# A change to a kernel

A Trainium2 kernel in Tile. Each change is traced through the code before it is run; then its result is given, and at the end why.

## The reference

~~~python
import math
import jax, jax.numpy as jnp
from jax import lax
import numpy as np
D_MODEL = 1024
BATCH = 1
SEQ = 512
DEPTH = 1
CONV_DIM = 1024
CONV_KERNEL = 31
N_HEADS = 8
QK_NOPE_DIM = 128
QK_ROPE_DIM = 64
V_HEAD_DIM = 128
Q_LORA_RANK = 384
KV_LORA_RANK = 256
ROPE_THETA = 10000.0
Q_BLOCK = 128
D_FF = 4 * D_MODEL
N_BRANCHES = 2
EPS = 1e-6
IN_WIDTHS = (2 * CONV_DIM, Q_LORA_RANK, KV_LORA_RANK, QK_ROPE_DIM, N_BRANCHES * D_MODEL)
IN_DIM = sum(IN_WIDTHS)
IN_SPLIT = tuple(int(v) for v in np.cumsum(IN_WIDTHS)[:-1])
kernel_name = "hybrid_conformer_mla_gated_block"
def rms_norm(x, g):
    xf = x.astype(jnp.float32)
    y = xf * lax.rsqrt(jnp.mean(xf * xf, axis=-1, keepdims=True) + EPS)
    return (y * g.astype(jnp.float32)).astype(x.dtype)
def layer_norm(x, g, b):
    xf = x.astype(jnp.float32)
    mu = jnp.mean(xf, axis=-1, keepdims=True)
    var = jnp.mean(jnp.square(xf - mu), axis=-1, keepdims=True)
    y = (xf - mu) * lax.rsqrt(var + EPS)
    return (y * g.astype(jnp.float32) + b.astype(jnp.float32)).astype(x.dtype)
def rope_tables(positions):
    inv_freq = 1.0 / (ROPE_THETA ** (jnp.arange(0, QK_ROPE_DIM, 2, dtype=jnp.float32) / QK_ROPE_DIM))
    ang = positions.astype(jnp.float32)[..., None] * inv_freq
    return jnp.cos(ang), jnp.sin(ang)
def apply_rope(t, cos, sin):
    t1, t2 = jnp.split(t, 2, axis=-1)
    cos = cos.astype(t.dtype)
    sin = sin.astype(t.dtype)
    return jnp.concatenate([t1 * cos - t2 * sin, t2 * cos + t1 * sin], axis=-1)
def causal_depthwise_conv(u, w, b):
    return lax.conv_general_dilated(
        u, w[:, None, :].astype(u.dtype), window_strides=(1,),
        padding=[(CONV_KERNEL - 1, 0)],
        dimension_numbers=("NWC", "WIO", "NWC"),
        feature_group_count=CONV_DIM) + b
def mla_attention(q_nope, q_rope, k_nope, k_rope, v):
    b, s, h, _ = q_nope.shape
    nb = s // Q_BLOCK
    scale = 1.0 / math.sqrt(QK_NOPE_DIM + QK_ROPE_DIM)
    qn = jnp.moveaxis(q_nope.reshape(b, nb, Q_BLOCK, h, QK_NOPE_DIM), 1, 0)
    qr = jnp.moveaxis(q_rope.reshape(b, nb, Q_BLOCK, h, QK_ROPE_DIM), 1, 0)
    k_idx = jnp.arange(s)
    def one_block(args):
        qn_b, qr_b, blk = args
        sc = (jnp.einsum("bqhd,bkhd->bhqk", qn_b, k_nope)
              + jnp.einsum("bqhr,bkr->bhqk", qr_b, k_rope)).astype(jnp.float32) * scale
        q_idx = blk * Q_BLOCK + jnp.arange(Q_BLOCK)
        causal = q_idx[:, None] >= k_idx[None, :]
        sc = jnp.where(causal[None, None], sc, -1e30)
        p = jax.nn.softmax(sc, axis=-1).astype(v.dtype)
        return jnp.einsum("bhqk,bkhd->bqhd", p, v)
    out = lax.map(one_block, (qn, qr, jnp.arange(nb)))
    return jnp.moveaxis(out, 0, 1).reshape(b, s, h * V_HEAD_DIM)
def token_mixer(h, cos, sin, w_in, conv_w, conv_b, conv_norm_g, conv_norm_b, w_conv_out,
                q_norm_g, w_uq, kv_norm_g, w_ukv, w_attn_out, w_out):
    b, s, _ = h.shape
    z = h @ w_in
    u_glu, q_lat, kv_lat, k_r, gate_logits = jnp.split(z, IN_SPLIT, axis=-1)
    ua, ub = jnp.split(u_glu, 2, axis=-1)
    u = ua * jax.nn.sigmoid(ub)
    u = causal_depthwise_conv(u, conv_w, conv_b)
    u = jax.nn.silu(layer_norm(u, conv_norm_g, conv_norm_b))
    y_a = u @ w_conv_out
    q = (rms_norm(q_lat, q_norm_g) @ w_uq).reshape(b, s, N_HEADS, QK_NOPE_DIM + QK_ROPE_DIM)
    q_nope, q_rope = jnp.split(q, [QK_NOPE_DIM], axis=-1)
    q_rope = apply_rope(q_rope, cos[:, :, None, :], sin[:, :, None, :])
    kv = (rms_norm(kv_lat, kv_norm_g) @ w_ukv).reshape(b, s, N_HEADS, QK_NOPE_DIM + V_HEAD_DIM)
    k_nope, v = jnp.split(kv, [QK_NOPE_DIM], axis=-1)
    k_rope = apply_rope(k_r, cos, sin)
    o = mla_attention(q_nope, q_rope, k_nope, k_rope, v)
    y_b = o @ w_attn_out
    g_a, g_b = jnp.split(jax.nn.sigmoid(gate_logits), N_BRANCHES, axis=-1)
    return (g_a * y_a + g_b * y_b) @ w_out
def setup_inputs(seed: int = 0) -> dict:
    key = jax.random.key(seed)
    ks = jax.random.split(key, 32)
    L = DEPTH
    def nrm(k, shape, fan_in, mult=1.0):
        return jax.random.normal(k, shape, jnp.float32) * (mult * fan_in ** -0.5)
    def gain(k, shape):
        return 1.0 + 0.05 * jax.random.normal(k, shape, jnp.float32)
    offsets = jax.random.randint(ks[2], (BATCH, 1), 0, 1024, dtype=jnp.int32)
    positions = offsets + jnp.arange(SEQ, dtype=jnp.int32)[None, :]
    return {
        "x": jax.random.normal(ks[0], (BATCH, SEQ, D_MODEL), jnp.float32),
        "c": jax.random.normal(ks[1], (BATCH, D_MODEL), jnp.float32),
        "positions": positions,
        "w_ada": nrm(ks[3], (L, D_MODEL, 6 * D_MODEL), D_MODEL, 0.2),
        "b_ada": 0.01 * jax.random.normal(ks[4], (L, 6 * D_MODEL), jnp.float32),
        "g_pre_mix": gain(ks[5], (L, D_MODEL)),
        "g_post_mix": gain(ks[6], (L, D_MODEL)),
        "g_pre_mlp": gain(ks[7], (L, D_MODEL)),
        "g_post_mlp": gain(ks[8], (L, D_MODEL)),
        "w_in": nrm(ks[9], (L, D_MODEL, IN_DIM), D_MODEL),
        "conv_w": nrm(ks[10], (L, CONV_KERNEL, CONV_DIM), CONV_KERNEL),
        "conv_b": 0.01 * jax.random.normal(ks[11], (L, CONV_DIM), jnp.float32),
        "conv_norm_g": gain(ks[12], (L, CONV_DIM)),
        "conv_norm_b": 0.01 * jax.random.normal(ks[13], (L, CONV_DIM), jnp.float32),
        "w_conv_out": nrm(ks[14], (L, CONV_DIM, D_MODEL), CONV_DIM),
        "q_norm_g": gain(ks[15], (L, Q_LORA_RANK)),
        "w_uq": nrm(ks[16], (L, Q_LORA_RANK, N_HEADS * (QK_NOPE_DIM + QK_ROPE_DIM)), Q_LORA_RANK),
        "kv_norm_g": gain(ks[17], (L, KV_LORA_RANK)),
        "w_ukv": nrm(ks[18], (L, KV_LORA_RANK, N_HEADS * (QK_NOPE_DIM + V_HEAD_DIM)), KV_LORA_RANK),
        "w_attn_out": nrm(ks[19], (L, N_HEADS * V_HEAD_DIM, D_MODEL), N_HEADS * V_HEAD_DIM),
        "w_out": nrm(ks[20], (L, D_MODEL, D_MODEL), D_MODEL),
        "w_mlp_in": nrm(ks[21], (L, D_MODEL, D_FF), D_MODEL),
        "w_mlp_out": nrm(ks[22], (L, D_FF, D_MODEL), D_FF),
    }
def reference(x, c, positions, w_ada, b_ada, g_pre_mix, g_post_mix, g_pre_mlp, g_post_mlp,
              w_in, conv_w, conv_b, conv_norm_g, conv_norm_b, w_conv_out,
              q_norm_g, w_uq, kv_norm_g, w_ukv, w_attn_out, w_out, w_mlp_in, w_mlp_out):
    cos, sin = rope_tables(positions)
    c_act = jax.nn.silu(c)
    for l in range(DEPTH):
        mod = c_act @ w_ada[l] + b_ada[l]
        shift1, scale1, gate1, shift2, scale2, gate2 = [m[:, None, :] for m in jnp.split(mod, 6, axis=-1)]
        h = rms_norm(x, g_pre_mix[l]) * (1.0 + scale1) + shift1
        y = token_mixer(h, cos, sin, w_in[l], conv_w[l], conv_b[l], conv_norm_g[l], conv_norm_b[l],
                        w_conv_out[l], q_norm_g[l], w_uq[l], kv_norm_g[l], w_ukv[l],
                        w_attn_out[l], w_out[l])
        x = x + gate1 * rms_norm(y, g_post_mix[l])
        h = rms_norm(x, g_pre_mlp[l]) * (1.0 + scale2) + shift2
        y = jnp.square(jax.nn.relu(h @ w_mlp_in[l])) @ w_mlp_out[l]
        x = x + gate2 * rms_norm(y, g_post_mlp[l])
    return x
_drawn_inputs = setup_inputs
def setup_inputs(seed=0):
    import zlib
    import numpy as np
    out = dict(_drawn_inputs(seed))
    spreads = {}
    factors = {'b_ada': 3.931,
     'g_pre_mix': 7.471,
     'g_post_mix': 8.0,
     'g_pre_mlp': 8.0,
     'g_post_mlp': 8.0,
     'conv_b': 58.298,
     'conv_norm_g': 8.0,
     'conv_norm_b': 64.0,
     'q_norm_g': 8.0,
     'kv_norm_g': 8.0}
    for name, (base, spread) in spreads.items():
        noise = np.random.default_rng([zlib.crc32(name.encode()), seed]).standard_normal(out[name].shape)
        drawn = base * np.exp(spread * noise) if base else spread * noise
        out[name] = __import__('jax').numpy.asarray(drawn.astype(out[name].dtype))
    for name, factor in factors.items():
        out[name] = (out[name] * factor).astype(out[name].dtype)
    return out
~~~

## The kernel

This version passes the check below. Parts that the changes do not touch are left out, as marked.

~~~python
import heapq
from contextlib import ExitStack
import numpy as np
import concourse.bass as bass
import concourse.tile as tile
from concourse import mybir
from concourse.masks import make_identity
from concourse._compat import with_exitstack
F32 = mybir.dt.float32
R32 = mybir.dt.float32r
I32 = mybir.dt.int32
AF = mybir.ActivationFunctionType
ALU = mybir.AluOpType
P = 128
T = 512
NT = T // P
D = 1024
KD = D // P
# ... lines 19 to 24 left out
FF = 4096
# ... lines 26 to 28 left out
C_QL = 2048
C_R2 = 2560
C_GA = 2752
C_GB = 3776
F_WORDS = 22400
R_WORDS = 28000
PUMPS = (6, 10, 7, 6, 5)
CONV_DVE = ((0, 1), (2, 3), (4, 5), (6, 7))
XDVE = (1, 3, 5, 7)
# ... lines 38 to 44 stand in the diff
SLOW = 4000.0
ADAS = (1, 1, 0, 4)
KGRP = ((2,), (3,), (4,), (5,), (6,), (7,))
HX, HA, HG, HC = 1.2e5, 1e5, 3e3, 1.1e5
class Arena:
    G = 8
    GRID = 64
    TOP = 384
    SLACK = 1500.0
    def __init__(self, tensor, words, past=None, replay=None):
# ... lines 55 to 57 left out
        self.owner = [None] * self.n
# ... lines 59 to 71 left out
    def alloc(self, words):
        n = -(-words // self.G)
        i = len(self.places)
        fr = self.freed
        want, gone = self.past[i] if self.past else (0.0, 0.0)
        if self.replay:
            at = self.replay[i]
        else:
            best, at = None, None
            for places in self.candidates(n):
                if at is not None:
                    break
                for j in places:
                    w = fr[j:j + n]
                    if None in w:
                        continue
                    key = max(w)
                    if self.past:
                        key = max(key + self.SLACK - want, 0.0)
                    if best is None or key < best:
                        best, at = key, j
                        if key == 0:
                            break
            if at is None:
                raise MemoryError(f"arena full: {words} words asked, {fr.count(None) * self.G} used of {self.n * self.G}")
        for j in range(at, at + n):
            fr[j] = None
            self.owner[j] = i
        self.places.append(at)
        self.gone.append(gone)
        return (at * self.G, words, n, i)
    def free(self, *bufs):
        for b in bufs:
            self.clock += 1
            o = b[0] // self.G
            t = self.gone[b[3]] if self.past else self.clock
            for j in range(o, o + b[2]):
                assert self.freed[j] is None
                self.freed[j] = t
    def v(self, b, pat=None, **kw):
        a = self.t[:, b[0]:b[0] + b[1]]
        return a.rearrange(pat, **kw) if pat else a
class Banks:
    def __init__(self, tensor, past=None, replay=None):
        self.t = tensor
        self.freed = {b: 0.0 for b in range(8)}
        self.owner = [None] * 8
# ... lines 119 to 121 left out
    def alloc(self):
        i = len(self.places)
        b = self.replay[i] if self.replay else min(self.freed, key=lambda q: self.freed[q])
        del self.freed[b]
        self.owner[b] = i
        self.places.append(b)
        return b
    def free(self, *bs):
        for b in bs:
            assert b not in self.freed
            self.clock += 1
            self.freed[b] = self.past[self.owner[b]][1] if self.past else self.clock
    def v(self, b, n=512, pat=None, **kw):
        a = self.t[:, b, :n]
        return a.rearrange(pat, **kw) if pat else a
class Op:
    __slots__ = ("i", "eng", "fn", "a", "k", "cost", "post", "deps", "succ", "dead", "t0", "t1", "ndep", "ready", "dma", "rank", "hurry", "bufs", "raw")
class Planner:
    NAMES = ("pe", "act", "dve", "pool", "sp")
    def __init__(self, nc, spaces):
        self.spaces = spaces
        self.real = dict(pe=nc.tensor, act=nc.scalar, dve=nc.vector, pool=nc.gpsimd, sp=nc.sync)
# ... lines 144 to 148 left out
        self.after = None
# ... lines 150 to 158 left out
    def region(ap):
        t = ap.tensor
        dims = [list(d) for d in ap.ap]
        name = t.name.split("_bitcast")[0]
        row = dims[0][0]
        if row == 0 or len(t.shape) < 2 or "dram" in name or "spill" in name:
            return name, range(ap.offset, ap.offset + 1)
        if name.startswith("rows"):
# ... lines 167 to 173 stand in the diff
        dims = [list(d) for d in ap.ap]
        if ap.tensor.name.split("_bitcast")[0].endswith("arena") or dims[0][0] == 0:
            dims = dims[1:]
        n = 1
        for s, c in reversed(dims):
            if s != n:
                break
            n *= c
        return 4 * n
    @staticmethod
    def free_size(ap):
        n = 1
        for _, c in ap.ap[1:]:
            n *= c
        return n
# ... lines 189 to 195 stand in the diff
                return 0.85 * n + 1, 190.0
            if ins[0].dtype == F32:
                return (213.0 if n == 1 else max(53.5, n / 2.4 + 2) * 4), 190.0
            return max(109.0, n / 2.4 + 13.3), 190.0
        scalars = sum(isinstance(v, bass.AP) and self.free_size(v) == 1 for v in ins) if n > 1 else 0
        if eng == "act":
            t = 0.833 * n + (51 if psum else 93) + 93 * scalars + (900 if AF.Sin in self.args else 0)
# ... lines 203 to 205 left out
        if eng == "dve":
            if fn in ("tensor_copy", "tensor_scalar"):
                return (1.04 if psum else 0.52) * n + 68 + 61 * scalars, 150.0
# ... lines 209 to 213 left out
        return (460.0 if ALU.pow in self.args else 160.0) + 1.0 * n, 150.0
    def record(self, eng, fn, a, k):
# ... lines 216 to 219 left out
        if "out" in names:
            outs.append(names.pop("out"))
        else:
            outs.append(aps.pop(0))
        if fn == "tensor_tensor_reduce":
            outs.append(aps.pop())
        if isinstance(names.get("accum_out"), bass.AP):
            outs.append(names.pop("accum_out"))
        ins = aps + [v for v in names.values() if isinstance(v, bass.AP)]
        o = Op()
        o.i, o.eng, o.fn, o.a, o.k = len(self.ops), eng, fn, a, k
        o.succ, o.dma, o.rank, o.hurry = [], None, len(self.ops) - self.boost, self.hurry
        o.cost, o.post = self.cost(eng, fn, outs, ins, k)
        o.post += self.slack if eng == "pool" else 0.0
        if fn == "dma_start":
            b = 4
# ... lines 236 to 242 stand in the diff
        o.bufs = set()
# ... lines 244 to 250 stand in the diff
                if u in lw:
                    deps.add(lw[u])
        o.raw = set(deps)
        for nm, units in wr:
            lw, rs = self.last_w.setdefault(nm, {}), self.reads.setdefault(nm, {})
            for u in units:
                if u in lw:
                    deps.add(lw[u])
                if u in rs:
                    deps.update(rs[u])
        for nm, units in rd:
            rs = self.reads[nm]
            for u in units:
                rs.setdefault(u, []).append(o.i)
        for nm, units in wr:
            lw, rs = self.last_w[nm], self.reads[nm]
            for u in units:
# ... lines 268 to 270 left out
        if self.after is not None:
            deps.add(self.after)
        o.deps = deps
        for d in deps:
            self.ops[d].succ.append(o.i)
        self.ops.append(o)
    def plan(self):
        ops = self.ops
        pe_t = 0.0
        big = sum(o.cost for o in ops if o.eng == "pe") + TAIL
        for o in ops:
            o.dead = big
            if o.eng == "pe":
                pe_t += o.cost
                o.dead = pe_t
        for o in reversed(ops):
            lat = o.post + (2.0 * o.dma if o.dma else 0.0)
# ... lines 288 to 291 left out
        free = {e: 0.0 for e in self.NAMES}
# ... lines 293 to 295 left out
        def key(o):
            return (o.rank, o.i) if o.eng == "pe" else (o.dead - o.hurry, o.i)
# ... lines 298 to 303 left out
        while len(order) < len(ops):
            while future and future[0][0] <= now:
                o = ops[heapq.heappop(future)[1]]
                heapq.heappush(heaps[o.eng], (key(o), o.i))
            for e in self.NAMES:
                if free[e] <= now and heaps[e]:
# ... lines 310 to 312 left out
                    if o.dma:
                        st = max(now + 1100.0, dma_free)
                        dma_free = st + o.dma
                        o.t1 = dma_free + 1100.0
                        landed.append(o.t1)
# ... lines 318 to 320 left out
                    order.append(o)
                    for s in o.succ:
                        q = ops[s]
                        q.ndep -= 1
                        q.ready = max(q.ready, o.t1 if (q.eng != o.eng or o.dma) else free[e] if e == "pe" else max(free[e], o.t1 - 30))
# ... lines 326 to 328 left out
            if future:
                nxt.append(future[0][0])
# ... lines 331 to 336 left out
    def lives(self):
        res = {}
        for nm, a in self.spaces.items():
            first, last = [None] * len(a.places), [0.0] * len(a.places)
            for o in self.ops:
                for sp, i in o.bufs:
                    if sp == nm:
                        end = o.t1 if o.dma else o.t0 + o.cost
                        last[i] = max(last[i], end)
                        if first[i] is None:
                            first[i] = min(o.t0, self.ready(o))
            res[nm] = [(f or 0.0, e) for f, e in zip(first, last)]
        return res
    def ready(self, o):
        t = max([self.ops[d].t1 for d in o.raw], default=0.0)
        return max(t, o.dead - LEAD) if o.dma else t
    def issue(self):
        order = self.plan()
        for o in order:
            getattr(self.real[o.eng], o.fn)(*o.a, **o.k)
        return order
@with_exitstack
def tile_hybrid_block(
# ... lines 360 to 365 left out
    w_attn_out: bass.AP, w_out: bass.AP, w_mlp_in: bass.AP, w_mlp_out: bass.AP,
    out: bass.AP,
):
# ... lines 369 to 374 left out
    w_mlp_in, w_mlp_out = w_mlp_in[0], w_mlp_out[0]
    const = ctx.enter_context(tc.tile_pool(name="const", bufs=1))
    psp = ctx.enter_context(tc.tile_pool(name="psp", bufs=1, space=bass.MemoryType.PSUM))
    FT = const.tile([P, F_WORDS], F32, name="f_arena")
    RT = const.tile([P, R_WORDS], R32, name="r_arena")
    RTF = RT.bitcast(F32)
    PT = psp.tile([P, 8, 512], F32, name="psum")
    tiles = {}
    def tile_of(shape, dtype, name):
        if name not in tiles:
# ... lines 385 to 391 stand in the diff
    nc.gpsimd.memset(ones, 1.0)
    nhalf = const.tile([P, 8], F32, name="nhalf")
    nc.gpsimd.memset(nhalf, -0.5)
    epsc = const.tile([P, 1], F32, name="epsc")
    nc.gpsimd.memset(epsc, EPS)
    mask = const.tile([P, T], F32, name="mask")
    nc.gpsimd.memset(mask, 0.0)
# ... lines 399 to 401 left out
    nc.scalar.copy(onesr, ones)
    def emit(past, replay):
        fa = Arena(FT, F_WORDS, past.get("f_arena"), replay.get("f_arena"))
        ra = Arena(RT, R_WORDS, past.get("r_arena"), replay.get("r_arena"))
        pb = Banks(PT, past.get("psum"), replay.get("psum"))
        plan = Planner(nc, dict(f_arena=fa, r_arena=ra, psum=pb))
        pe, act, dve, pool, sp = (plan.engine(e) for e in Planner.NAMES)
# ... lines 409 to 411 left out
        def mm3(ps, L, Rr, first, last, **kw):
            pe.matmul(ps, lhsT=L[0], rhs=Rr[0], start=first, stop=False, **kw)
            pe.matmul(ps, lhsT=L[0], rhs=Rr[1], start=False, stop=False, **kw)
            pe.matmul(ps, lhsT=L[1], rhs=Rr[0], start=False, stop=last, **kw)
        def split(src, hb, lb, pat=None, **kw):
            act.copy(ra.v(hb, pat, **kw), src)
            dve.tensor_tensor(ra.v(lb, pat, **kw), src, rf(hb, pat, **kw), ALU.subtract)
        def pair(words):
            return ra.alloc(words), ra.alloc(words)
        def load(words, src, pat=None, **kw):
            b = fa.alloc(words)
            sp.dma_start(out=fa.v(b, pat, **kw), in_=src)
            return b
        class W:
            def __init__(self, src, a, b):
                self.a, self.b = a, b
                self.h, self.l = pair(a * b)
                act.copy(ra.v(self.h, "p (a b) -> p a b", a=a), src)
                dve.tensor_tensor(ra.v(self.l, "p (a b) -> p a b", a=a), src,
                                  rf(self.h, "p (a b) -> p a b", a=a), ALU.subtract)
# ... lines 432 to 436 left out
            def free(self):
                ra.free(self.h, self.l)
        def wunit(src, k0, c0, nk, nc_):
            wb = load(nk * nc_, src[k0 * P:(k0 + nk) * P, c0:c0 + nc_].rearrange("(k p) n -> p k n", p=P),
# ... lines 441 to 451 left out
        def rstd(o, ssq, scale, base=None):
            n = o.shape[1]
            act.activation(o, ssq, AF.Identity, scale=scale, bias=epsc[:, 0:1] if base is None else base)
            pool.tensor_tensor(o, o, nhalf[:, :n], ALU.pow)
        plan.hurry = HC
        c8 = tile_of([8, P], F32, "c8")
        sp.dma_start(out=c8, in_=c[0].rearrange("(a p) -> a p", p=P))
# ... lines 459 to 506 left out
        act.activation(tmp8, cT, AF.Tanh, scale=0.5)
# ... lines 508 to 628 left out
        plan.after = ada_end
        row_loads(1, ("gpl", g_pre_mlp), ("cb", conv_b), ("cng", conv_norm_g), ("cnb", conv_norm_b),
                  ("qg", q_norm_g), ("kvg", kv_norm_g))
        sp.dma_start(out=pos4, in_=positions[0].rearrange("(a p) -> a p", p=P))
        cwr = fa.alloc(2 * P)
        cw_rows = conv_w.rearrange("t (a p) -> (t a) p", p=P)
        for r0, r1, at in ((0, P, 0), (P, P + 112, 0), (P + 112, TAPS * KD, 112)):
            c0 = P if r0 else 0
            sp.dma_start(out=fa.v(cwr)[at:at + r1 - r0, c0:c0 + P], in_=cw_rows[r0:r1])
        plan.after = None
# ... lines 639 to 654 left out
        NR = DR // 2
# ... lines 656 to 721 left out
        def lat_gemm():
            NL = (QL + KL + DR) // 2
# ... lines 724 to 736 left out
            ws = [wunit(w_in, kh, C_QL + NL, 2, NL) for kh in range(0, KD, 2)]
# ... lines 738 to 750 left out
        def rope(o, src, t0, nt, nh):
            n = nt * nh * DR
            tb = fa.alloc(2 * n)
            A, B = (fa.v(tb)[:, i * n:(i + 1) * n] for i in range(2))
# ... lines 755 to 757 left out
            A, B = (O.rearrange("p (m s i) -> p m s i", s=2, i=NR) for O in (A, B))
# ... lines 759 to 761 left out
        def lat_norm():
            s = stat(4 * NT)
            for t in range(NT):
                j = ra.alloc(QL)
                act.activation(ra.v(j), fa.v(latF[t])[:, 0:QL], AF.Square, scale=float(QL ** -0.5), accum_out=s[:, 2 * t:2 * t + 1])
                act.activation(ra.v(j)[:, 0:KL], fa.v(latF[t])[:, QL:QL + KL], AF.Square, scale=float(KL ** -0.5),
                               accum_out=s[:, 2 * t + 1:2 * t + 2])
# ... lines 769 to 780 left out
            for f in range(5):
# ... lines 782 to 785 left out
                h_, l_ = pair(T)
# ... lines 787 to 798 left out
        def glu_tile(ct, s, n):
            bb = [pb.alloc() for _ in range(n)]
# ... lines 801 to 809 left out
        for ct in range(NB + 1, KD, 2):
            bb = [glu_tile(ct, s, 2) for s in (1, 0)]
# ... lines 812 to 817 left out
        plan.after = g1_end
# ... lines 819 to 822 left out
        plan.after = None
# ... lines 824 to 870 left out
        def v_pair(pr):
# ... lines 872 to 877 left out
            for tp in range(2):
                b = pb.alloc()
                for t2 in range(2):
                    t = tp * 2 + t2
                    o = pb.v(b)[:, t2 * 256:(t2 + 1) * 256].rearrange("p (h c) -> p h c", h=2)
                    for k in range(2):
                        L = lat(3 + k, t * P, P)
                        mm3(o, L, (wh[0][:, k, :, DN:], wh[1][:, k, :, DN:]), k == 0, k == 1)
                sl = slice(tp * 512, (tp + 1) * 512)
# ... lines 887 to 916 left out
        def scores(h):
            qh, ql, kh, kl = qkh[h]
            sm = []
            for i in range(NT):
                n = (i + 1) * P
                sl = slice(i * P, n)
# ... lines 923 to 940 left out
        def pv(h):
# ... lines 942 to 944 left out
            bs = (b0, b1, b2)
# ... lines 946 to 953 left out
            for bi, n in ((0, 512), (1, 512), (2, 256)):
# ... lines 955 to 958 left out
                else:
                    h_, l_ = pair(n)
# ... lines 961 to 981 left out
            h_, l_ = pair(T)
# ... lines 983 to 1028 left out
        def feat_gemm(wsrc, c0, rhs, evac, pumped=0, groups=(2, 2, 2, 2)):
            ct = 0
            for n in groups:
                bs = [pb.alloc() for _ in range(n)]
# ... lines 1033 to 1089 left out
        def layer_norm():
# ... lines 1091 to 1109 left out
            for t in range(NT):
                sl = slice(t * P, (t + 1) * P)
# ... lines 1112 to 1116 left out
            for ct in range(KD):
# ... lines 1118 to 1124 left out
                hl = pair(T)
# ... lines 1126 to 1141 left out
        def co_evac(ct, b):
# ... lines 1143 to 1145 left out
            hl = pair(T)
# ... lines 1147 to 1151 left out
        for hl in vT:
            ra.free(*hl)
        def gate_row(part, gp, factor):
            acc = ada_acc[part]
            G, bb = fa.alloc(D), fa.alloc(D)
            sp.dma_start(out=fa.v(bb), in_=b_ada[:, part * D:(part + 1) * D].broadcast_to([P, D]))
            sp.dma_start(out=fa.v(G), in_=gp.broadcast_to([P, D]))
            hl = pair(D)
            split(fa.v(acc), *hl)
            for hf in range(2):
                sl = slice(hf * 512, (hf + 1) * 512)
# ... lines 1163 to 1171 left out
        def late_mod():
            G1 = gate_row(2, g_post_mix, 0.5)
            for part in (3, 4):
                acc = ada_acc[part]
# ... lines 1176 to 1182 left out
                if part == 3:
                    dve.tensor_tensor(mod[:, 2], fa.v(sums), col("bada", 24, 8), ALU.add)
                else:
                    dve.tensor_tensor(mod[:, 3], fa.v(sums), b1p[:, 8:16], ALU.add)
                    dve.tensor_tensor(mod[:, 3], mod[:, 3], col("gpl", 0, 8), ALU.mult)
# ... lines 1188 to 1190 left out
        xr = []
        for t in range(NT):
            b = fa.alloc(D)
            sp.dma_start(out=fa.v(b), in_=x[t * P:(t + 1) * P, :])
            xr.append(b)
# ... lines 1196 to 1201 left out
        for k0 in range(0, KD, 2):
            w = wunit(w_out, k0, 0, 2, 512)
            for k in range(2):
                for t in range(NT):
                    mm3(pb.v(ys[t, 0]), yl(t, k0 + k), w(k, 0, 512), k0 + k == 0, k0 + k == KD - 1)
# ... lines 1207 to 1211 left out
        NCH = 4
        HPC = FF // P // NCH
# ... lines 1214 to 1216 left out
        for tp in range(2):
            xn = []
            for t in (2 * tp, 2 * tp + 1):
                for k in range(KD):
                    mm3(pb.v(ys[t, 1]), yl(t, k), wo[k // 2](k % 2, 0, 512), k == 0, k == KD - 1)
# ... lines 1222 to 1225 left out
                for nh in range(2):
                    act.activation(fa.v(j), pb.v(ys[t, nh]), AF.Square, accum_out=s[:, nh:nh + 1])
                fa.free(j)
                act.activation(s[:, 2:3], s[:, 0:1], AF.Identity, scale=0.25 / D, bias=epsc[:, 0:1])
                rstd(s[:, 3:4], s[:, 1:2], 0.25 / D, s[:, 2:3])
                y = fa.alloc(D)
                for nh in range(2):
                    sl = slice(nh * 512, (nh + 1) * 512)
                    dve.scalar_tensor_tensor(fa.v(y)[:, sl], pb.v(ys[t, nh]), s[:, 3:4], fa.v(G1)[:, sl], op0=ALU.mult, op1=ALU.mult)
                    pb.free(ys[t, nh])
                dve.tensor_tensor(fa.v(xr[t]), fa.v(xr[t]), fa.v(y), ALU.add)
# ... lines 1237 to 1243 stand in the diff
                for m in mT:
                    ra.free(*m)
                ws0[0, 1] = wunit(w_mlp_in, 4, 0, 4, 256)
                ws0.update(hid_weights(0, 4, 2))
            if tp == 0:
                h2[:] = [pair(T) for _ in range(KD)]
                h2f[:] = [fa.alloc(4 * T) for _ in range(2)]
            hsl = slice(tp * 256, (tp + 1) * 256)
            for k2 in range(KD // 2):
# ... lines 1253 to 1257 left out
                for q in range(2):
# ... lines 1259 to 1261 left out
                    if k == 0:
                        act.activation(hb, ps, AF.Identity, scale=mod[:, 3, k:k + 1], bias=mod[:, 2, k:k + 1])
                        dve.tensor_scalar(v, ps, mod[:, 3, k:k + 1], mod[:, 2, k:k + 1], ALU.mult, ALU.add)
                    else:
                        act.activation(v, ps, AF.Identity, scale=mod[:, 3, k:k + 1], bias=mod[:, 2, k:k + 1])
                        act.copy(hb, v)
                    dve.tensor_tensor(lb, v, rf(h2[k][0])[:, hsl], ALU.subtract)
                pb.free(b)
            fa.free(*xn)
# ... lines 1271 to 1277 stand in the diff
            def get(j, n):
# ... lines 1279 to 1285 stand in the diff
                return fa.v(b, "p (a b) -> p a b", a=4)
            def a_form(src):
                hl = pair(1024)
                split(src, *hl, "p (a b) -> p a b", a=4)
                return hl
            def b_form(bl):
                return [W(fa.v(b, "p (k n) -> p k n", k=2), 2, 512) for b in bl]
# ... lines 1293 to 1305 stand in the diff
            def two():
                return [pb.alloc() for _ in range(2)]
            a11, b11 = a_form(A(0, 0)), block(0, 0)
            ba = two()
            product(a11, b_form(b11), ba, True)
            banked(0, 0, ba)
            a12, b21 = a_form(A(0, 1)), block(1, 0)
            bc_ = two()
            product(a12, b_form(b21), bc_, True)
            banked(0, 0, bc_)
            pb.free(*bc_)
            b12, b22 = block(0, 1), block(1, 1)
            t1 = b11
            b_sub(t1, b12, b11)
            t2 = [fa.alloc(1024) for _ in range(2)]
            b_sub(t2, b22, t1)
            s1, s2 = fa.alloc(1024), fa.alloc(1024)
            dve.tensor_tensor(a3(s1), A(1, 0), A(1, 1), ALU.add)
            dve.tensor_tensor(a3(s2), a3(s1), A(0, 0), ALU.subtract)
            product(a_form(a3(s2)), b_form(t2), ba, False)
            banked(0, 1, ba)
            t4 = b21
            b_sub(t4, b21, t2)
            fa.free(*t2)
            bb = two()
# ... lines 1331 to 1350 stand in the diff
        def h2_sums():
            Y = {(j, i): k4(fa.v(h2f[j]))[:, :, 256 * i:256 * i + 256] for j in range(2) for i in range(2)}
            for nm, o, a, b in ((3, (0, 1), (1, 1), (0, 1)), (1, (0, 0), None, (0, 0)), (2, (1, 1), (1, 1), (0, 0)),
                                (4, (1, 0), (1, 0), (1, 1))):
                if nm == 1:
                    dve.tensor_tensor(Y[0, 0], Y[1, 1], Y[0, 0], ALU.subtract)
                    dve.tensor_tensor(Y[0, 0], Y[0, 0], Y[0, 1], ALU.subtract)
                else:
                    dve.tensor_tensor(Y[o], Y[a], Y[b], ALU.subtract)
                hl = pair(1024)
                act.copy(k4(ra.v(hl[0])), Y[o])
                dve.tensor_tensor(k4(ra.v(hl[1])), Y[o], k4(rf(hl[0])), ALU.subtract)
                h2s_[nm] = hl
            fa.free(*h2f)
        def strassen_in(hv, n0, c0):
            def x_(i, j):
                return load(1024, w_mlp_in[512 * j:512 * j + 512, c0 + 256 * i:c0 + 256 * i + 256]
                            .rearrange("(k p) n -> p k n", p=P), "p (k n) -> p k n", k=4)
            def sub(o, a, b, op=ALU.subtract):
                dve.tensor_tensor(fa.v(o), fa.v(a), fa.v(b), op)
            def product(xb, y, b, first):
                w = W(fa.v(xb, "p (k n) -> p k n", k=4), 4, 256)
                if isinstance(y, tuple):
                    ys_ = [h2s(4 * y[0] + k, 256 * y[1], 256) for k in range(4)]
                else:
                    ys_ = [tuple(k4(ra.v(q))[:, k] for q in h2s_[y]) for k in range(4)]
                for m in range(2):
                    for k in range(4):
                        mm3(pb.v(b)[:, m * 256:(m + 1) * 256], w(k, m * P, P), ys_[k], first and m == 0 and k == 0, k == 3,
                            skip_group_check=True)
                w.free()
            def o(i, n):
                return hv[:, n0 + 2 * i:n0 + 2 * i + 2, 256 * n:256 * n + 256]
            def ps(b):
                return pb.v(b, 512, "p (m t) -> p m t", m=2)
            def keep(i, n, b):
                act.copy(o(i, n), ps(b))
            def done(i, n, b):
                v = o(i, n)
                dve.tensor_tensor(v, ps(b), v, ALU.add)
                act.activation(v, v, AF.Relu)
                act.activation(v, v, AF.Square)
            x11, x12 = x_(0, 0), x_(0, 1)
            ba, bb, bc_ = (pb.alloc() for _ in range(3))
            product(x11, (0, 0), ba, True)
            keep(0, 0, ba)
            product(x12, (1, 0), bc_, True)
            done(0, 0, bc_)
            pb.free(bc_)
            x21, x22 = x_(1, 0), x_(1, 1)
            s1, s2 = fa.alloc(1024), fa.alloc(1024)
            sub(s1, x21, x22, ALU.add)
            sub(s2, s1, x11)
            product(s2, 2, ba, False)
            keep(0, 1, ba)
            product(s1, 1, bb, True)
            fa.free(s1)
            keep(1, 1, bb)
            sub(x21, x11, x21)
            fa.free(x11)
            product(x21, 3, ba, False)
            fa.free(x21)
            done(1, 1, ba)
            sub(x12, x12, s2)
            fa.free(s2)
            product(x12, (1, 1), bb, False)
            fa.free(x12)
            done(0, 1, bb)
            pb.free(bb)
            product(x22, 4, ba, False)
            fa.free(x22)
            v = o(1, 0)
            act.activation(v, ps(ba), AF.Relu)
            act.activation(v, v, AF.Square)
            pb.free(ba)
        for ch in range(NCH):
            hid = fa.alloc(HPC * T)
            hv = fa.v(hid, "p (k t) -> p k t", k=HPC)
            GRP = 4 if ch == 0 else 2
            for n0 in range(0, HPC, GRP):
                if (ch, n0 - n0 % 4) in SIN:
                    if n0 % 4 == 0:
                        if not h2s_:
                            h2_sums()
                        strassen_in(hv, n0, (ch * HPC + n0) * P)
                        if ch >= NCH - 2:
                            take(late, 2 * ADAS[1])
                        if (ch, n0) == SIN[-1]:
                            for nm in list(h2s_):
                                ra.free(*h2s_.pop(nm))
                    continue
                bs = [pb.alloc() for _ in range(GRP)]
                ws = ws0 if ch == 0 and n0 == 0 else hid_weights(ch * HPC + n0, GRP)
                step = 256 if ch == 0 and n0 == 0 else T
                for t0 in range(0, T, step):
                    for i in range(GRP):
                        for k in range(KD):
                            mm3(pb.v(bs[i])[:, t0:t0 + step], ws[i - i % 2, k // 4](k % 4, (i % 2) * P, P), h2s(k, t0, step),
                                k == 0, k == KD - 1)
                for w in ws.values():
                    w.free()
                for i in range(GRP):
                    r = fa.alloc(T)
                    act.activation(fa.v(r), pb.v(bs[i]), AF.Relu)
                    act.activation(hv[:, n0 + i], fa.v(r), AF.Square)
                    fa.free(r)
                    pb.free(bs[i])
                if ch >= NCH - 2:
                    take(late, ADAS[1])
            if ch == NCH - 1:
                for p_ in h2 + list(h2s_.values()):
                    ra.free(*p_)
# ... lines 1463 to 1470 stand in the diff
                add_block(mi, nh, bs)
                plan.hurry = 0.0
            def add_block(mi, nh, bs):
                n = seen[mi, nh] = seen.get((mi, nh), 0) + 1
                done = n == (1 if (mi, nh) == (1, 0) else 2)
# ... lines 1476 to 1505 stand in the diff
    plan.plan()
    best = plan
    for _ in range(PASSES):
        try:
            plan = emit(plan.lives(), {})
        except MemoryError:
            break
# ... lines 1513 to 1515 left out
    if plan is not best:
        plan = emit({}, {n: a.places for n, a in best.spaces.items()})
    plan.issue()
_INS = ['x', 'c', 'positions', 'w_ada', 'b_ada', 'g_pre_mix', 'g_post_mix', 'g_pre_mlp', 'g_post_mlp',
        'w_in', 'conv_w', 'conv_b', 'conv_norm_g', 'conv_norm_b', 'w_conv_out', 'q_norm_g', 'w_uq',
        'kv_norm_g', 'w_ukv', 'w_attn_out', 'w_out', 'w_mlp_in', 'w_mlp_out']
_OUTS = [((1, 512, 1024), 'float32')]
def kernel(**inputs):
# ... lines 1524 to 1530 left out
    for name in _INS:
        a = _np.ascontiguousarray(inputs[name])
        arrays[f"in_{name}_dram"] = a
        args.append(nc.dram_tensor(f"in_{name}_dram", a.shape, _mybir.dt.from_np(a.dtype), kind="ExternalInput").ap())
    for i, (shape, dtype) in enumerate(_OUTS):
        dt = _mybir.dt.from_np(_np.dtype(dtype))
        args.append(nc.dram_tensor(f"out_{i}_dram", shape, dt, kind="ExternalOutput").ap())
# ... lines 1538 to 1542 left out
~~~

## The check

Each version is built for the chip and then run in the instruction-level simulator with its race detector on. The run must end, and the outputs must be finite and agree with the reference within bounds. A version can fail by a data race, a semaphore race, a deadlock, NaN or inf, wrong values, a read of memory that it has not written, or a refusal by the build. The simulator fills memory that was never written with NaN and refuses most reads of bytes that still belong to an earlier tile. Tile gives a tile its slot at its first write; tiles of one tag take their slots in the order in which the code first writes them, while other ready work may be reordered; a deadlock over slots is found when the kernel is built. The race detector takes semaphore waits and drains, with what follows from them, as order. Queue order serves between TensorE's matmuls and transposes, except in the row-tile case below; on another engine it does not order a compute instruction's write after an earlier compute instruction's read, whatever the distance. It also counts as data races, when nothing orders them, two engines on one PSUM bank and 32-partition quadrant, reads included; two matmuls from different row tiles of one tiling mode into one bank and quadrant; and two Pool instructions in which different Q7 cores both read or both write the same 16 partitions, the cores being counted from each operand's start partition. A wait on an engine's compute instruction covers its earlier compute instructions. Most reads of SBUF or PSUM bytes last written under another tensor's name are refused, padding included.

## Change 1, to the kernel above

~~~diff
--- before.py
+++ after.py
@@ -38,7 +38,7 @@
 VDVE = 2
 TAIL = 2e4
 PV32 = (3,)
-SIN = ((0, 4), (1, 0), (1, 4), (2, 4))
+SIN = ((0, 4), (1, 0), (1, 4), (2, 0), (2, 4), (3, 0), (3, 4))
 DEPTH = 8
 PASSES = 14
 LEAD = 15000.0
@@ -167,7 +167,7 @@
             return name, range(ap.offset // row, ap.offset // row + dims[0][1])
         lo = ap.offset % row
         hi = lo + sum((n - 1) * s for s, n in dims[1:])
-        u = 512 if name.startswith("psum") else 8 if "arena" in name else 1
+        u = 256 if name.startswith("psum") else 8 if "arena" in name else 1
         return name, range(lo // u, hi // u + 1)
     @staticmethod
     def run(ap):
@@ -189,7 +189,7 @@
     def cost(self, eng, fn, outs, ins, k):
         n = max(self.free_size(o) for o in (ins if fn == "reduce_sum" else outs))
         if fn == "dma_start":
-            return 375.0, 2000.0
+            return (1200.0, 3000.0) if eng == "pool" else (375.0, 2000.0)
         psum = any(r.tensor.name.startswith("psum") for r in ins + outs)
         if eng == "pe":
             if fn == "transpose":
@@ -236,7 +236,7 @@
             for _, c in outs[0].ap:
                 b *= c
             n = min(self.run(outs[0]), self.run(ins[0]), 4096)
-            o.dma = b * (13.0 + 0.0385 * n) / (16 * n)
+            o.dma = b * (13.0 + 0.0385 * n) / (16 * n) * (2 if eng == "pool" else 1)
         deps = set()
         rd = [self.region(r) for r in ins]
         wr = [self.region(w) for w in outs]
@@ -244,7 +244,7 @@
         for nm, units in rd + wr:
             for sp in self.spaces:
                 if nm.startswith(sp):
-                    o.bufs.add((sp, self.spaces[sp].owner[units[0]]))
+                    o.bufs.add((sp, self.spaces[sp].owner[units[0] // 2 if sp == "psum" else units[0]]))
         for nm, units in rd:
             lw, rs = self.last_w.setdefault(nm, {}), self.reads.setdefault(nm, {})
             for u in units:
@@ -385,7 +385,7 @@
             tiles[name] = const.tile(shape, dtype, name=name)
         return tiles[name]
     hD = [tc.dram_tile([P, KD * T], F32, name=f"h_spill{i}") for i in range(2)]
-    xD = [tc.dram_tile([P, D], F32, name=f"x_spill{t}") for t in range(NT)]
+    yD = [tc.dram_tile([P, D], F32, name=f"y_spill{t}") for t in range(NT)]
     ident = const.tile([P, P], F32, name="ident")
     make_identity(nc, ident)
     ones = const.tile([P, P], F32, name="ones")
@@ -1237,7 +1237,9 @@
                 act.activation(fa.v(y), fa.v(xr[t]), AF.Square, accum_out=s[:, 4:5])
                 rstd(s[:, 5:6], s[:, 4:5], 1.0 / D)
                 dve.tensor_scalar(fa.v(y), fa.v(xr[t]), s[:, 5:6], None, ALU.mult)
-                sp.dma_start(out=xD[t], in_=fa.v(xr[t]))
+                for nh in range(2):
+                    sl = slice(nh * 512, (nh + 1) * 512)
+                    sp.dma_start(out=out[t * P:(t + 1) * P, sl], in_=fa.v(xr[t])[:, sl])
                 fa.free(xr[t])
                 xn.append(y)
             if tp == 1:
@@ -1271,7 +1273,7 @@
         fa.free(G1)
         def h2s(k, a, n):
             return tuple(ra.v(b)[:, a:a + n] for b in h2[k])
-        ysb = []
+        ysb = {}
         G2, fin = None, []
         late = ada_units((5,))
         def blocks_of(wsrc, k0):
@@ -1279,7 +1281,7 @@
                 return [load(1024, wsrc[(k0 + 4 * j + 2 * u) * P:(k0 + 4 * j + 2 * u + 2) * P, n * 512:(n + 1) * 512]
                              .rearrange("(k p) n -> p k n", p=P), "p (k n) -> p k n", k=2) for u in range(2)]
             return get
-        def strassen(hv, block, banked):
+        def strassen(hv, block, banked, parts=1):
             def A(i, j):
                 return hv[:, 4 * j:4 * j + 4, 256 * i:256 * i + 256]
             def a3(b):
@@ -1293,13 +1295,15 @@
             def b_sub(o, x, y):
                 for u in range(2):
                     dve.tensor_tensor(fa.v(o[u]), fa.v(x[u]), fa.v(y[u]), ALU.subtract)
-            def product(hl, ws, bs, first):
+            def product(hl, ws, bs, first, parts=1):
                 h_, l_ = (ra.v(b, "p (a b) -> p a b", a=4) for b in hl)
                 for tt in range(2):
                     sl = slice(tt * P, (tt + 1) * P)
-                    for k in range(4):
-                        mm3(pb.v(bs[tt]), (h_[:, k, sl], l_[:, k, sl]), ws[k // 2](k % 2, 0, 512), first and k == 0, k == 3,
-                            skip_group_check=True)
+                    n = 512 // (parts if tt else 1)
+                    for c in range(0, 512, n):
+                        for k in range(4):
+                            mm3(pb.v(bs[tt])[:, c:c + n], (h_[:, k, sl], l_[:, k, sl]), ws[k // 2](k % 2, c, n),
+                                first and k == 0, k == 3, skip_group_check=True)
                 for w in ws:
                     w.free()
                 ra.free(*hl)
@@ -1331,20 +1335,21 @@
             product(a_form(a3(s1)), b_form(t1), bb, True)
             fa.free(*t1)
             banked(1, 1, bb)
-            s3 = s1
+            fa.free(s1)
+            s4 = s2
+            dve.tensor_tensor(a3(s4), A(0, 1), a3(s2), ALU.subtract)
+            product(a_form(a3(s4)), b_form(b22), bb, False)
+            fa.free(s4)
+            banked(0, 1, bb)
+            pb.free(*bb)
+            s3 = fa.alloc(1024)
             dve.tensor_tensor(a3(s3), A(0, 0), A(1, 0), ALU.subtract)
             t3 = b12
             b_sub(t3, b22, b12)
             product(a_form(a3(s3)), b_form(t3), ba, False)
-            fa.free(s3, *t3)
+            fa.free(s3, *t3, *b22)
             banked(1, 1, ba)
-            s4 = s2
-            dve.tensor_tensor(a3(s4), A(0, 1), a3(s2), ALU.subtract)
-            product(a_form(a3(s4)), b_form(b22), bb, False)
-            fa.free(s4, *b22)
-            banked(0, 1, bb)
-            pb.free(*bb)
-            product(a_form(A(1, 1)), b_form(t4), ba, False)
+            product(a_form(A(1, 1)), b_form(t4), ba, False, parts)
             fa.free(*t4)
             banked(1, 0, ba)
             pb.free(*ba)
@@ -1463,8 +1468,6 @@
                 take(late)
                 G2 = gate_row(5, g_post_mlp, 1.0)
                 fin = [stat(4) for _ in range(NT)]
-            if ch == 0:
-                ysb = [fa.alloc(D) for _ in range(NT)]
             seen = {}
             def banked(mi, nh, bs):
                 plan.hurry = HG if ch == NCH - 1 else 0.0
@@ -1476,30 +1479,48 @@
                 sl = slice(nh * 512, (nh + 1) * 512)
                 for tt in range(2):
                     t = 2 * mi + tt
-                    y = fa.v(ysb[t])[:, sl]
-                    if ch == 0 and n == 1:
-                        act.copy(y, pb.v(bs[tt]))
-                    else:
-                        dve.tensor_tensor(y, pb.v(bs[tt]), y, ALU.add)
                     if ch < NCH - 1 or not done:
+                        part = fa.alloc(512)
+                        act.copy(fa.v(part), pb.v(bs[tt]))
+                        if ch == 0 and n == 1:
+                            sp.dma_start(out=yD[t][:, sl], in_=fa.v(part))
+                        else:
+                            pool.dma_start(out=yD[t][:, sl], in_=fa.v(part), accum_op=ALU.add)
+                        fa.free(part)
                         continue
+                    b = load(512, yD[t][:, sl])
                     s = fin[t]
-                    i = seen[t] = seen.get(t, -1) + 1
-                    j = ra.alloc(512)
-                    act.activation(ra.v(j), y, AF.Square, accum_out=s[:, i:i + 1])
-                    ra.free(j)
-                    dve.tensor_tensor(y, y, fa.v(G2)[:, sl], ALU.mult)
-                    if i == 0:
+                    ysb.setdefault(t, []).append((b, sl))
+                    lastb = len(ysb[t]) == 2
+                    if lastb:
+                        act.activation(s[:, 2:3], s[:, 0:1], AF.Identity, bias=epsc[:, 0:1])
+                    n = 256 if lastb and t == NT - 1 else 512
+                    for c in range(0, 512, n):
+                        y = fa.v(b)[:, c:c + n]
+                        dve.tensor_tensor(y, pb.v(bs[tt])[:, c:c + n], y, ALU.add)
+                        j = ra.alloc(n)
+                        if not lastb:
+                            act.activation(ra.v(j), y, AF.Square, scale=D ** -0.5, accum_out=s[:, 0:1])
+                        elif c + n < 512:
+                            act.activation(ra.v(j), y, AF.Square, scale=D ** -0.5, accum_out=s[:, 1:2])
+                            act.activation(s[:, 2:3], s[:, 1:2], AF.Identity, bias=s[:, 2:3])
+                        else:
+                            dve.tensor_tensor_reduce(ra.v(j), y, y, 1.0 / D, s[:, 2:3], ALU.mult, ALU.add, s[:, 3:4])
+                            pool.tensor_tensor(s[:, 3:4], s[:, 3:4], nhalf[:, :1], ALU.pow)
+                        ra.free(j)
+                        if mi == 1:
+                            dve.tensor_tensor(y, y, fa.v(G2)[:, sl][:, c:c + n], ALU.mult)
+                    if not lastb:
                         continue
-                    act.activation(s[:, 2:3], s[:, 0:1], AF.Identity, scale=1.0 / D, bias=epsc[:, 0:1])
-                    rstd(s[:, 3:4], s[:, 1:2], 1.0 / D, s[:, 2:3])
-                    xb = load(D, xD[t])
-                    for hf in range(2):
-                        sh = slice(hf * 512, (hf + 1) * 512)
-                        dve.scalar_tensor_tensor(fa.v(ysb[t])[:, sh], fa.v(ysb[t])[:, sh], s[:, 3:4], fa.v(xb)[:, sh],
-                                                 op0=ALU.mult, op1=ALU.add)
-                        sp.dma_start(out=out[t * P:(t + 1) * P, sh], in_=fa.v(ysb[t])[:, sh])
-            strassen(hv, blocks_of(w_mlp_out, ch * HPC), banked)
+                    for b, sh in ysb[t]:
+                        if mi == 0:
+                            dve.scalar_tensor_tensor(fa.v(b), fa.v(b), s[:, 3:4], fa.v(G2)[:, sh], op0=ALU.mult, op1=ALU.mult)
+                            pool.dma_start(out=out[t * P:(t + 1) * P, sh], in_=fa.v(b), accum_op=ALU.add)
+                            continue
+                        xb = load(512, out[t * P:(t + 1) * P, sh])
+                        dve.scalar_tensor_tensor(fa.v(b), fa.v(b), s[:, 3:4], fa.v(xb), op0=ALU.mult, op1=ALU.add)
+                        sp.dma_start(out=out[t * P:(t + 1) * P, sh], in_=fa.v(b))
+            strassen(hv, blocks_of(w_mlp_out, ch * HPC), banked, 2 if ch == NCH - 1 else 1)
             fa.free(hid)
         return plan
     plan = emit({}, {})
~~~

### Trace

1. The hunks in order:
   - `SIN` gains (2,0), (3,0) and (3,4).
   - `region` uses PSUM units of 256 words instead of 512.
   - Pool DMA costs and rates change, and the `owner` lookup halves PSUM units.
   - `x_spill` tiles become `y_spill`. The residual x now goes to `out` in two halves.
   - `ysb` becomes a dict.
   - `strassen` and `product` gain `parts`, and the two late products swap.
   - The initial `ysb` allocation goes. `banked`/`add_block` accumulate in DRAM `yD` by Pool DMA, and the tail statistic uses `tensor_tensor_reduce`.

2. SIN. For ch 2 and ch 3, `GRP` is 2, so n0 runs 0, 2, 4, 6. Only `n0 % 4 == 0` calls `strassen_in`, and the others continue. `h2s_` is filled once, at (0,4). It is popped when `(ch, n0) == SIN[-1]`, now (3,4), after its last product. Later `h2 + list(h2s_.values())` holds only h2, so nothing is freed twice. `take(late, 2 * ADAS[1])` stands in for two single takes.

3. PSUM owner index. A row is 8*512 = 4096 words. Bank 7 starts at 3584, and 3584//256 = 14, 14//2 = 7. The last word gives unit 15, which also belongs to bank 7. Indices stay within 8.

4. Can the finer unit let the planner break an accumulation? Hardware edges come from Tile, which the Trainium skill's PSUM page does not need here: the risk is issue order on TensorE. That page says a `first_mm` clears written-bits over the whole 2 KiB bank on the quadrants written, so two open groups that both start in one bank and quadrant spoil each other. Three places use half-bank outputs.

5. `strassen_in`: start is set only for `first and m == 0 and k == 0`, on columns 0:256. The m=1 chain, columns 256:512, no longer has an edge to it. Could m=1 issue first? Both first matmuls read h halves made by one `W` copy and the same kind of y. They differ only in the earlier readers of their bank half. Later banks are evacuated by whole `ps(b)` reads, so both become ready together, and `(o.rank, o.i)` places m=0 first. Afterwards no further start occurs, so interleaving is harmless. An earlier tenant with half evacuations, the h2 transposes, lies a whole group back.

6. `v_pair`: t2=0 and t2=1 each have start at `k == 0` in one bank. Within one half, the WAW chain keeps mm1, mm2, mm3 in order. Across halves the edge is gone. If mm2 of t2=0 waits for the low weights, or k=1 waits for lat 4, then t2=1's start can issue first and clear the bank's bits. The next matmul of t2=0 would overwrite its partial sum. TensorE takes the lowest rank among ready work, so this needs an operand stall inside a group. `lat(3 + k)` and both weight splits are made by code in lines left out. Where operands are ready at the group's start, rank order keeps t2=0 whole. The hazard is possible, not shown to occur.

7. First hidden group: `step = 256` gives two starts per bank, t0=0 and t0=256. The t0=256 start needs tp=1's h2. The t0=0 chain needs tp=0's h2 and all four weights of `ws0`. `ws0[0, 1]` is recorded before the tp=1 transposes, and its consumers have the earlier deadline. Four banks times 8 k times 3 matmuls at about 109 ns is 10 us of work ranked ahead. An inversion requires weights later than the whole second-half normalisation chain. It remains schedule dependent.

8. `product` with parts=2: used with `first` False only, `bs[1]` columns 0:256 then 256:512. No start is issued, so the bits persist and each half adds. `ws[k // 2](k % 2, c, n)` covers the right weight columns.

9. Reordered strassen: t1 = b12-b11, t2 = b22-t1 and t4 = b21-t2 precede the move. `s4 = s2` gives A12-s2 before s2 is freed. s1 is freed after its product. b22 survives to `b_sub(t3, b22, b12)` and is freed once there. bb receives s1*t1 then s4*b22. ba receives P1, s2*t2, s3*t3, then A22*t4. Output sums are unchanged.

10. yD writers. At ch 0, (0,0), (0,1) and (1,1) have n=1 as a plain store and n=2 as an add; (1,0) has one store. At ch 1 and 2 all calls add. At ch 3 undone calls add and done calls load. Thus each half is stored before the first add. `region` gives key 0 or 512 under each spill name, and the WAW and RAW edges follow. The Trainium skill's DMA page warns that an accumulate must wait for the earlier DMA's semaphore; Tile draws these from accesses to the DRAM tile. Accumulate from GpSimd is the permitted engine.

11. `out` accesses: x is stored at offsets t*P*1024 + 0 or 512, and the same slices are later added to or loaded. "dram" in the name sends it to the same offset rule, so the planner keeps order. Each freed `xr` slot also makes its next writer wait for the store. In mi=1 the load completes before the vector op that feeds the final store. Every element is written once before it is read.

12. Does `n = 256` inside `add_block` damage the next tt? `done` is already computed, and that path is at ch 3, where `ch == 0 and n == 1` is irrelevant.

13. Statistics: scale D^-0.5 inside Square gives sum/D in s0. s2 = s0 + eps. For t<3 the reduce adds sum/D of the second half, seeded by s2, into s3. For t=3, columns 0:256 go to s1, are added to s2, and columns 256:512 are reduced. Then pow by -0.5. `record` pops the last AP as a second output, so s3 is a write and s2 a read. Squares are taken before the G2 multiply. mi=0 applies s3*G2 and adds to x; mi=1 multiplies by G2 first, then s3, plus x. Both match the reference.

14. Space: the old `ysb` held 4*1024 words through all chunks. The new one holds 8*512 only at the end, plus short parts. Pressure falls.

15. The DRAM and arithmetic paths close. An open place is steps 6 and 7: two starting groups in one bank without a planner edge, which on the chip would give wrong values if a stall falls inside a group. No printed line forces that stall, and rank order works against it. The forecast is a pass, the riskiest access being the second start in a `v_pair` bank, held back only by `(o.rank, o.i)`.

Verdict before the run: it passes the check (chance of passing: 66 in 100).

### Result

The version passed the check. It also gave the right result on a Trainium2 chip.

## Why change 1 passed

A near version gave wrong values:

~~~text
output 0 (1, 512, 1024): relative error 2.636e-01 (under 2e-2 is asked for); farthest at (0, 221, 781): 11.554038047790527 for 0.5589208602905273
~~~

From that version to this one (the hunks that bear on the fault; 9 others are left out):

~~~diff
--- before.py
+++ after.py
@@ -1239,5 +1238,7 @@
                 rstd(s[:, 5:6], s[:, 4:5], 1.0 / D)
                 dve.tensor_scalar(fa.v(y), fa.v(xr[t]), s[:, 5:6], None, ALU.mult)
-                sp.dma_start(out=xD[t], in_=fa.v(xr[t]))
+                for nh in range(2):
+                    sl = slice(nh * 512, (nh + 1) * 512)
+                    sp.dma_start(out=out[t * P:(t + 1) * P, sl], in_=fa.v(xr[t])[:, sl])
                 fa.free(xr[t])
                 xn.append(y)
@@ -1465,6 +1469,4 @@
                 G2 = gate_row(5, g_post_mlp, 1.0)
                 fin = [stat(4) for _ in range(NT)]
-            if ch == NCH - 1:
-                ysb = [load(D, yD[t]) for t in range(NT)]
             seen = {}
             def banked(mi, nh, bs):
@@ -1487,25 +1489,37 @@
                         fa.free(part)
                         continue
-                    y = fa.v(ysb[t])[:, sl]
-                    dve.tensor_tensor(y, pb.v(bs[tt]), y, ALU.add)
-                    if not done:
+                    b = load(512, yD[t][:, sl])
+                    s = fin[t]
+                    ysb.setdefault(t, []).append((b, sl))
+                    lastb = len(ysb[t]) == 2
+                    if lastb:
+                        act.activation(s[:, 2:3], s[:, 0:1], AF.Identity, bias=epsc[:, 0:1])
+                    n = 256 if lastb and t == NT - 1 else 512
+                    for c in range(0, 512, n):
+                        y = fa.v(b)[:, c:c + n]
+                        dve.tensor_tensor(y, pb.v(bs[tt])[:, c:c + n], y, ALU.add)
+                        j = ra.alloc(n)
+                        if not lastb:
+                            act.activation(ra.v(j), y, AF.Square, scale=D ** -0.5, accum_out=s[:, 0:1])
+                        elif c + n < 512:
+                            act.activation(ra.v(j), y, AF.Square, scale=D ** -0.5, accum_out=s[:, 1:2])
+                            act.activation(s[:, 2:3], s[:, 1:2], AF.Identity, bias=s[:, 2:3])
+                        else:
+                            dve.tensor_tensor_reduce(ra.v(j), y, y, 1.0 / D, s[:, 2:3], ALU.mult, ALU.add, s[:, 3:4])
+                            pool.tensor_tensor(s[:, 3:4], s[:, 3:4], nhalf[:, :1], ALU.pow)
+                        ra.free(j)
+                        if mi == 1:
+                            dve.tensor_tensor(y, y, fa.v(G2)[:, sl][:, c:c + n], ALU.mult)
+                    if not lastb:
                         continue
-                    s = fin[t]
-                    i = seen[t] = seen.get(t, -1) + 1
-                    j = ra.alloc(512)
-                    act.activation(ra.v(j), y, AF.Square, accum_out=s[:, i:i + 1])
-                    ra.free(j)
-                    dve.tensor_tensor(y, y, fa.v(G2)[:, sl], ALU.mult)
-                    if i == 0:
-                        continue
-                    act.activation(s[:, 2:3], s[:, 0:1], AF.Identity, scale=1.0 / D, bias=epsc[:, 0:1])
-                    rstd(s[:, 3:4], s[:, 1:2], 1.0 / D, s[:, 2:3])
-                    xb = load(D, xD[t])
-                    for hf in range(2):
-                        sh = slice(hf * 512, (hf + 1) * 512)
-                        dve.scalar_tensor_tensor(fa.v(ysb[t])[:, sh], fa.v(ysb[t])[:, sh], s[:, 3:4], fa.v(xb)[:, sh],
-                                                 op0=ALU.mult, op1=ALU.add)
-                        sp.dma_start(out=out[t * P:(t + 1) * P, sh], in_=fa.v(ysb[t])[:, sh])
-            strassen(hv, blocks_of(w_mlp_out, ch * HPC), banked)
+                    for b, sh in ysb[t]:
+                        if mi == 0:
+                            dve.scalar_tensor_tensor(fa.v(b), fa.v(b), s[:, 3:4], fa.v(G2)[:, sh], op0=ALU.mult, op1=ALU.mult)
+                            pool.dma_start(out=out[t * P:(t + 1) * P, sh], in_=fa.v(b), accum_op=ALU.add)
+                            continue
+                        xb = load(512, out[t * P:(t + 1) * P, sh])
+                        dve.scalar_tensor_tensor(fa.v(b), fa.v(b), s[:, 3:4], fa.v(xb), op0=ALU.mult, op1=ALU.add)
+                        sp.dma_start(out=out[t * P:(t + 1) * P, sh], in_=fa.v(b))
+            strassen(hv, blocks_of(w_mlp_out, ch * HPC), banked, 2 if ch == NCH - 1 else 1)
             fa.free(hid)
         return plan
~~~

The easiest break was the planner's view of the DRAM accumulators. For spill and dram names `region` returns `range(ap.offset, ap.offset + 1)`: one key, the start offset, whatever the length. The Pool adds in `add_block` write `yD[t][:, sl]` with key 0 or 512. The planner reorders on these keys before Tile sees the instructions; Tile can then order only the issued sequence.

The near version read whole rows with `ysb = [load(D, yD[t]) for t in range(NT)]`. That access has key 0 only, so no planner edge ties it to the accumulates at 512. It could be issued ahead of them, and the second half would miss earlier contributions. The message fits: finite values, no race, farthest at (0, 221, 781), column 781 in the half from 512, token row 221 in t=1. Which add was missed is not printed; a chunk 2 add is likely.

Here `b = load(512, yD[t][:, sl])` has the same offset as the store and adds of its half, so RAW and WAW edges hold. `out` follows the same grain: x is stored by `out[t * P:(t + 1) * P, sl]` in two halves, and the later Pool add, load and final store use the same two offsets. The deciding rule comes from the code, in `region`. The DMA skill page requires waiting for the earlier DMA; Tile supplies that once issue order is right.

The trace in hindsight. The forecast was right. Step 10 decided it: "`region` gives key 0 or 512 under each spill name" is the protecting fact, and step 11 extends it to `out`. Neither notes that a full-row access would be seen at key 0 only, and step 15 put the chief risk in a `v_pair` bank instead.

Step 7 is false in "at about 109 ns is 10 us": for n=256 the printed cost is max(109, 256/2.4 + 13.3) = 120 ns, so 4*8*3 = 96 matmuls take about 11.5 us. Its claim that consumers "have the earlier deadline" names no comparison: by the printed `o.dead = pe_t`, set in recorded order, the t0=0 matmuls start with an earlier deadline than those of t0=256, but a later one than the tp=1 transposes. Step 4's "Three places use half-bank outputs" is short: `product` with `parts` of 2, in step 8, is another, though it issues no start. Steps 5 and 6 leaned partly on left-out lines. The pass settles that the schedule built did not spoil the half-bank groups; other schedules were not run.

To carry over. When a planner keys DRAM accesses by start offset alone, check that every load, store and accumulate of a buffer uses the same split, since a full-row read gets no edge to writes of its second half.
